# A change to a kernel

A Trainium2 kernel in Tile. Each change is traced through the code before it is run; then its result is given, and at the end why.

## The inputs

From the reference program:

~~~python
D_MODEL = 1024
BATCH = 1
SEQ = 512
DEPTH = 2
DEEPNORM_ALPHA = (2.0 * DEPTH) ** 0.25
DEEPNORM_BETA = (8.0 * DEPTH) ** -0.25
LN_EPS = 1e-5
N_ATTN_HEADS = 8
REL_BUCKETS = 32
REL_MAX_DIST = 2048
A_HEADS = 8
A_HEAD_DIM = D_MODEL // 16
A_WIDTH = A_HEADS * A_HEAD_DIM
A_PATTERNS = ((128, 1), (512, 4), (2048, 16))
A_BLOCK = 128
B_HEADS = 4
B_HEAD_DIM = D_MODEL // 8
B_WIDTH = B_HEADS * B_HEAD_DIM
B_CHUNK = 128
B_CONV = 4
AB_AQ = 0
AB_AK = AB_AQ + A_WIDTH
AB_AV = AB_AK + A_WIDTH
AB_BQ = AB_AV + A_WIDTH
AB_BK = AB_BQ + B_WIDTH
AB_BV = AB_BK + B_WIDTH
AB_BO = AB_BV + B_WIDTH
AB_BI = AB_BO + B_WIDTH
AB_BF = AB_BI + B_HEADS
AB_PROJ = AB_BF + B_HEADS
AB_MIX = A_WIDTH + B_WIDTH
C_HEADS = 8
C_GROUPS = 2
C_HPG = C_HEADS // C_GROUPS
C_HEAD_DIM = D_MODEL // 8
C_WIDTH = C_HEADS * C_HEAD_DIM
CMP_BLOCK = 32
CMP_STRIDE = 16
CMP_HIDDEN = 256
SLC_BLOCK = 64
SLC_TOP_N = 16
WIN = 512
C_QBLOCK = 64
C_OFF_KV = C_WIDTH
C_PROJ = C_OFF_GATE + 3 * C_HEADS
~~~

The reference program's inputs, by name, type and shape:

~~~text
x: float32 [1, 512, 1024]
rel_bias: float32 [32, 8]
ln_g: float32 [2, 2, 1024]
ln_b: float32 [2, 2, 1024]
ab_w_in: float32 [1, 1024, 3592]
ab_gate_b: float32 [1, 8]
ab_conv: float32 [1, 4, 1024]
ab_head_norm: float32 [1, 512]
ab_w_out: float32 [1, 1024, 1024]
c_w_in: float32 [1, 1024, 2584]
c_gate_b: float32 [1, 24]
c_cmp_pos: float32 [1, 2, 32, 128]
c_cmp_w1: float32 [1, 2, 4096, 256]
c_cmp_w2: float32 [1, 2, 256, 128]
c_w_out: float32 [1, 1024, 1024]
moe_wr_g: float32 [2, 1024, 4]
moe_br_g: float32 [2, 4]
moe_wr_e: float32 [2, 4, 1024, 4]
moe_br_e: float32 [2, 4, 4]
moe_w_gate: float32 [2, 16, 1024, 512]
moe_w_up: float32 [2, 16, 1024, 512]
moe_w_down: float32 [2, 16, 512, 1024]
~~~

## The kernel

This version passes the check below. Parts that the changes do not touch are left out, as marked.

~~~python
import math
from contextlib import ExitStack
import concourse.bass as bass
import concourse.tile as tile
from concourse import mybir
from concourse._compat import with_exitstack
F32 = mybir.dt.float32
F32R = mybir.dt.float32r
BF16 = mybir.dt.bfloat16
I32 = mybir.dt.int32
AF = mybir.ActivationFunctionType
OP = mybir.AluOpType
# ... lines 13 to 16 left out
S, D, P = 512, 1024, 128
NB = S // P
KT = D // P
E, H = 16, 512
# ... lines 21 to 30 left out
RING, RA, SPLITS = 9, 4, 4
def view(ap, offset, dims):
    return bass.AP(tensor=ap.tensor, offset=ap.offset + offset, ap=dims)
# ... lines 34 to 37 left out
class Stream:
    def __init__(self, k):
        self.k = k
        self.chunks = []
        self.raw = {}
# ... lines 43 to 48 left out
    def load(self, n, pool, queue=None, tag="raw", room=False):
        if n >= len(self.chunks) or n in self.raw:
            return
        queue = queue or self.k.nc.sync
        if tag == "raw":
            t = pool.tile([P, 4096], F32, name="raw")
            self.raw[n] = [t[:, q * 1024:(q + 1) * 1024] for q in range(4)]
            loads = [queue.dma_start(t[:, i * 2048:(i + 1) * 2048], self.chunks[n][:, i * 2048:(i + 1) * 2048])
                     for i in range(2)]
        else:
            self.raw[n] = [pool.tile([P, 1024], F32, name=tag) for _ in range(4)]
            loads = [queue.dma_start(t, self.chunks[n][:, q * 1024:(q + 1) * 1024])
                     for q, t in enumerate(self.raw[n])]
        for x in loads:
# ... lines 63 to 65 left out
            self.loads.append(x.ins)
    def high(self, n, q, engine=None):
        k = self.k
        h = k.split.tile([P, 1024], F32R, name="sh")
        r = self.raw[n][q]
# ... lines 71 to 75 left out
    def low(self, n, q, engine=None):
# ... lines 77 to 79 left out
        r = self.raw[n][q]
# ... lines 81 to 93 left out
def rsqrt(k, v, n, tag):
    nc = k.nc
    y = k.small.tile([P, n], F32, name=tag + "y", bufs=2)
# ... lines 97 to 101 left out
def ln_stats(k, x, st=None):
    nc = k.nc
    if st is None:
        st = k.small.tile([P, 2, 6], F32, name="lnst", bufs=2)
        for w in range(2):
            nc.vector.bn_stats(st[:, w], x[w])
    mv = k.small.tile([P, 2], F32, name="lnmv", bufs=2)
    nc.vector.bn_aggr(mv, st.rearrange("p a b -> p (a b)"))
    r = k.small.tile([P, 1], F32, name="lnr", bufs=2)
    nc.scalar.activation(r, mv[:, 1:2], AF.Sqrt, bias=k.eps)
    return mv, r
def ln_alone(k, x, t, gb, mv, r):
    nc = k.nc
    for w in range(2):
        c = slice(w * 512, w * 512 + 512)
        nc.vector.scalar_tensor_tensor(t[:, c], x[w], mv[:, 0:1], gb[:, 0, c], op0=OP.subtract, op1=OP.mult)
        if w == 0:
            nc.vector.reciprocal(r, r)
        nc.vector.scalar_tensor_tensor(t[:, c], t[:, c], r, gb[:, 1, c], op0=OP.mult, op1=OP.add)
def ln_scale(k, x, t, mv, r, shared=False):
# ... lines 122 to 125 left out
    b = k.small.tile([P, 1], F32, name="lnb", bufs=2)
# ... lines 127 to 129 left out
def ln_affine(k, t, gb, shared=False):
    nc = k.nc
    c = [slice(w * 512, w * 512 + 512) for w in range(2)]
    for w in range(2):
        nc.vector.tensor_tensor(t[:, c[w]], t[:, c[w]], gb[:, 0, c[w]], op=OP.mult)
    for w in range(2):
        eng = nc.vector if shared and w else nc.gpsimd
        eng.tensor_tensor(t[:, c[w]], t[:, c[w]], gb[:, 1, c[w]], op=OP.add)
# ... lines 138 to 140 left out
        self.before = {}
# ... lines 142 to 160 left out
def bank(k, name):
    return k.ps.tile([P, 512], F32, name=name, bufs={"acc": 2, "s": 2, "pt": 2, "x": 1, "o": 1}[name])
# ... lines 163 to 165 left out
def weights_blocks(k, n, xh, xl, evac):
    nc, st = k.nc, k.stream
    ps = {}
    def step(eb, part):
        q = part
        if part == 0:
            ps[eb] = bank(k, "acc")
# ... lines 173 to 182 left out
def tokens_blocks(k, n, xh, xl, evac):
    nc, st = k.nc, k.stream
    def step(tb):
        ps = bank(k, "acc")
# ... lines 187 to 202 left out
def out_blocks(k, n, yh, yl, evac, ahead=True, pairs=(), parted=False):
    nc, st = k.nc, k.stream
    banks = {}
    def step(tb, w, part=None):
        if not part:
            banks[tb, w] = bank(k, "acc")
        ps = banks[tb, w]
# ... lines 210 to 219 left out
    def pair(tb):
        ps = [bank(k, "acc") for _ in range(2)]
# ... lines 222 to 237 left out
def out_first(k, n, yh, yl, xsrc, tt):
# ... lines 239 to 242 left out
        nc.vector.scalar_tensor_tensor(t, t, ALPHA, ps, op0=OP.mult, op1=OP.add)
    def residual(j):
        tt.append(k.s["de"[j]].tile([P, 2, D], F32, name="s"))
        nc.gpsimd.dma_start(tt[j], view(xsrc, j * 256 * D, [[D, P], [P * D, 2], [1, D]]))
    return residual, out_blocks(k, n, yh, yl, evac, parted=True)
def out_second(k, n, yh, yl, tt, which, moe):
    nc = k.nc
    gb = k.s["a"].tile([P, 2, D], F32, name="s")
    nc.gpsimd.dma_start(gb, view(k.gb, which * 2 * D, [[0, P], [D, 2], [1, D]]))
    rows = [tt[tb // 2][:, tb % 2] for tb in range(NB)]
    st = {}
    def evac(tb, w, c, ps):
        nc.vector.tensor_tensor(rows[tb][:, c], rows[tb][:, c], ps, op=OP.add)
        if w == 0:
            st[tb] = k.small.tile([P, 2, 6], F32, name="lnst", bufs=2)
# ... lines 258 to 260 left out
    with k.order:
        for tb in range(NB + 1):
# ... lines 263 to 280 left out
            if tb:
                ln_affine(k, rows[tb - 1], gb, end)
# ... lines 283 to 285 left out
def small_proj(k, w, m, xh, xl):
# ... lines 287 to 291 left out
    ps = bank(k, "acc")
# ... lines 293 to 295 left out
def softmax(k, Pt, i, sp, bias, mul=None):
# ... lines 297 to 299 left out
    st = k.small.tile([P, 2], F32, name="smx", bufs=8)
# ... lines 301 to 308 left out
def turned(k, Pt, kb, halves=False):
    nc = k.nc
    n = 512 - P * kb
    pp = bank(k, "pt")
    for i in range(kb, NB):
        nc.tensor.transpose(pp[:, P * (i - kb):P * (i - kb) + P], Pt[:, POFF[i] + P * kb:POFF[i] + P * kb + P], k.ident)
    if halves and kb < NB - 1:
        pt = [k.w2.tile([P, 512], F32R, name="w2k") for _ in range(2)]
        nc.scalar.copy(pt[0][:, :n], pp[:, :n])
        nc.vector.tensor_tensor(pt[1][:, :n], pp[:, :n], pt[0][:, :n].bitcast(F32), op=OP.subtract)
        return pt
    pt = k.w2.tile([P, 512], F32, name="w2k")
    nc.scalar.copy(pt[:, :n], pp[:, :n])
    return pt
# ... lines 323 to 348 left out
def raw_halves(k):
    t = k.rawA.tile([P, 2, 4, S], F32R, name="raw")
    return t[:, 0], t[:, 1]
def bias_tables(k, a):
    nc = k.nc
    t = k.s["d"].tile([32, 4, NY], F32, name="s")
    rb = k.small.tile([32, 8], F32, name="rb")
    nc.gpsimd.dma_start(t[:, 0], a["oneh"])
    nc.gpsimd.dma_start(rb, a["rel_bias"])
    nc.gpsimd.dma_start(t[0:8, 1:3], view(a["radd"], 0, [[0, 8], [NY, 2], [1, NY]]))
# ... lines 359 to 364 left out
    for h in range(8):
        nc.gpsimd.dma_start(k.rows[h].rearrange("w p y -> p w y"), view(k.row, h * 2 * NY, [[0, P], [NY, 2], [1, NY]]))
def bias_tile(k, which, h):
    t = k.bt.tile([P, 512], F32, name="bt")
    k.nc.gpsimd.dma_start(t, view(k.rows[h], which * P * NY + P - 1, [[NY - 1, P], [1, 512]]))
    return t
def transposed(k, t, hi, lo=None, groups=(0, 1)):
    nc = k.nc
    n = t.shape[0]
    for g in groups:
        pp = k.ps.tile([P, 4, P], F32, name="pt", bufs=2)
# ... lines 376 to 380 left out
def mixer_ab(k, a, moe, prefetch):
    nc, st = k.nc, k.stream
    small = k.small
    ch = k.ch_ab
    def slot(n, shape=(P, 4, S), dtype=F32):
        return k.s[n].tile(list(shape), dtype, name="s")
    for n in ch[0:2]:
        t = k.rawA.tile([P, 4096], F32, name="raw")
        st.raw[n] = [t[:, q * 1024:(q + 1) * 1024] for q in range(4)]
    for q in range(4):
        for n in ch[0:2]:
            nc.sync.dma_start(st.raw[n][q], st.chunks[n][:, q * 1024:q * 1024 + 1024])
    st.load(ch[2], k.rawA)
    def loadnext(i):
        if i < len(ch):
            st.load(ch[i], k.rawA)
    cw = small.tile([P, 8, 4], F32, name="convw")
# ... lines 398 to 402 left out
    gbias = small.tile([36, 1], F32, name="gbias")
    nc.gpsimd.dma_start(gbias[0:4], view(a["ab_gate_b"], 0, [[1, 4], [1, 1]]))
    nc.gpsimd.dma_start(gbias[32:36], view(a["ab_gate_b"], 4, [[1, 4], [1, 1]]))
# ... lines 406 to 426 left out
    four = [bank(k, n) for n in ("acc", "acc", "s", "s")]
    with InOrder(k):
        for q in range(4):
            x = st.raw[ch[0]][q].rearrange("p (a b) -> p a b", a=2)
# ... lines 431 to 475 left out
    pc = k.ps.tile([P, 2, NB, 4], F32, name="pt", bufs=2)
    for tb in range(NB):
        nc.tensor.transpose(pc[:, 0, tb], li[:, tb * P:(tb + 1) * P], k.ident[:4, :4])
        nc.tensor.transpose(pc[:, 1, tb], t[:, tb * P:(tb + 1) * P], k.ident[:4, :4])
    cols = small.tile([P, 2, NB, 4], F32, name="gcols")
# ... lines 481 to 483 left out
    nc.gpsimd.dma_start(hgb, view(a["ab_head_norm"], 0, [[0, P], [1, 512]]))
# ... lines 485 to 492 left out
    def mlstm_head(h):
# ... lines 494 to 496 left out
        for sb in range(NB):
# ... lines 498 to 508 left out
            W.append(w)
        for tb in range(NB):
# ... lines 511 to 516 left out
    def mlstm_end():
        r = small.tile([P, 4, NB], F32, name="mr")
        mv = small.tile([P, 4, NB, 2], F32, name="mmv")
        bs = small.tile([P, 4, NB, 6], F32, name="mbs")
        v = small.tile([P, 4, NB], F32, name="mvv")
# ... lines 522 to 533 left out
        for tb in range(NB):
# ... lines 535 to 539 left out
    def mlstm_out(tb):
        pp = k.ps.tile([P, 4, P], F32, name="pt", bufs=2)
# ... lines 542 to 558 left out
    for tb in range(NB):
# ... lines 560 to 565 left out
    class Unit:
# ... lines 567 to 577 left out
        def turn(self, kb):
            return turned(k, self.Pt, kb) if kb < NB else None
# ... lines 580 to 598 left out
    k.right.close()
    prefetch(2)
    out_second(k, ch[9], [yx[0][:, j] for j in range(4)], [yx[1][:, j] for j in range(4)], tt, 0, moe)
def mixer_c(k, a, xs, pre, vv, moe, prefetch):
    nc, st = k.nc, k.stream
    small = k.small
# ... lines 605 to 607 left out
    def slot(n, shape=(P, 4, S), dtype=F32):
        return k.s[n].tile(list(shape), dtype, name="s")
    def loadnext(i):
        if i < len(ch):
            st.load(ch[i], k.rawA)
    wg = k.p5.tile([P, KT, 24], F32, name="p5")
    nc.gpsimd.dma_start(wg, a["cg"])
    gbias = small.tile([24, 1], F32, name="gbc")
    nc.gpsimd.dma_start(gbias, view(a["c_gate_b"], 0, [[1, 24], [1, 1]]))
    pos = small.tile([P, 2, 32], F32, name="cpos")
# ... lines 618 to 620 left out
    fold = small.tile([P, 64], F32, name="fold")
# ... lines 622 to 629 left out
    pg = k.ps.tile([P, NB, 24], F32, name="pt", bufs=2)
    for tb in range(NB):
        nc.tensor.transpose(pg[:, tb], gs[:, tb * P:(tb + 1) * P], k.ident[:24, :24])
    gates = small.tile([P, NB, 24], F32, name="gates")
# ... lines 634 to 637 left out
    for kv in range(2):
# ... lines 639 to 652 left out
        ps = bank(k, "acc")
# ... lines 654 to 666 left out
        pf = k.ps.tile([P, 2, 64], F32, name="pt", bufs=2)
# ... lines 668 to 679 left out
        if kv == 0:
            for hb in range(2):
                nc.tensor.matmul(pc[:, :62], w2[:, 0, hb], u[:, hb], start=hb == 0, stop=hb == 1)
            kc = small.tile([P, 2, 31], F32, name="kcmp")
            nc.vector.tensor_copy(kc, pc[:, :62].rearrange("p (g n) -> p g n", g=2))
        else:
            vc = small.tile([31, 2, P], F32, name="vcmp")
# ... lines 687 to 705 left out
    class Unit:
        def __init__(self, h, br):
            self.h, self.br, self.g = h, br, h // 4
        def scores(self, i):
            h, br = self.h, self.br
            if i == NB - 1:
                self.Pt = k.p5.tile([P, 1280], F32, name="p5")
                if br == 0:
                    head["bt"] = bias_tile(k, 1, h)
                    head["pc"] = small.tile([P, NB, 32], F32, name="pc", bufs=1)
# ... lines 716 to 726 left out
            s2 = small.tile([P, 2], F32, name="smc", bufs=4)
# ... lines 728 to 736 left out
        def turn(self, kb):
            if kb < NB:
                return turned(k, self.Pt, kb, True)
# ... lines 740 to 782 left out
    k.right.close()
    prefetch(2)
    out_second(k, ch[10], [yx[0][:, j] for j in range(4)], [yx[1][:, j] for j in range(4)], tt, 2, moe)
class Moe:
    def __init__(self, k, a, layer):
        self.k, self.a, self.layer = k, a, layer
        nc = k.nc
        self.h = k.hmid[layer]
        self.acc = k.hacc[layer]
        self.last = 3 * E - 2 + layer
        self.wr = k.keep.tile([P, KT, 20], F32, name="wr")
        nc.gpsimd.dma_start(self.wr, a["wr"][layer])
        self.br = k.keep.tile([P, 20], F32, name="br")
        nc.gpsimd.dma_start(self.br, view(a["br"], layer * 20, [[0, P], [1, 20]]))
        self.lg = k.keep.tile([P, NB, 5, 4], F32, name="lg")
        self.pay = k.keep.tile([P, NB, 16, 6], BF16, name="rpay")
        nc.gpsimd.memset(self.pay[:, :, :, 2:3], 0.0)
        for tb in range(NB):
            nc.gpsimd.tensor_copy(self.pay[:, tb, :, 0:2], mid(k.tok[:, tb], 16))
    def prepare(self):
        k, nc = self.k, self.k.nc
        gbt = k.small.tile([P, 2, KT], F32, name="gbt")
        nc.gpsimd.dma_start(gbt, self.a["gbt"][2 * self.layer])
# ... lines 806 to 825 left out
    def scaled(self, tb, t):
# ... lines 827 to 829 left out
        for w in range(2):
            c, ha = slice(w * 512, w * 512 + 512), self.ha[:, (2 * tb + w) % 3]
            nc.scalar.activation(ha, t[:, c], AF.Copy, scale=ALPHA)
            nc.sync.dma_start(self.acc[tb * P:(tb + 1) * P, c], ha)
    def route(self):
        k, nc = self.k, self.k.nc
        sm = k.small
# ... lines 837 to 854 left out
        pp = k.ps.tile([P, 8, 16], F32, name="pt", bufs=2)
        for tb in range(NB):
# ... lines 857 to 859 left out
        for tb in range(NB):
# ... lines 861 to 863 left out
        flags = k.keep.tile([P, 8], I32, name="rfl")
        ox = self.ox.rearrange("p a b -> p (a b)")
        over = ox[:, 124:188].rearrange("p (a e) -> p a e", a=4)
        def later():
            for i, most in enumerate(MOST):
                nc.vector.scalar_tensor_tensor(over[:, i], pp[:, 4], float(most), k.pow2, op0=OP.is_gt, op1=OP.mult)
            nc.vector.tensor_reduce(ox[:, 0:4], over, axis=AX.X, op=OP.add)
# ... lines 871 to 878 left out
            self.flags = {i: nc.values_load(flags[0:1, i:i + 1], engines=(pe, act, dve, pool), min_val=0,
                                            max_val=2 ** E - 1) for i in (0, 3)}
            self.many = {(x, i): nc.values_load(flags[0:1, i:i + 1], engines=(x,), min_val=0, max_val=2 ** E - 1)
# ... lines 882 to 901 left out
        for tb in range(NB):
# ... lines 903 to 914 left out
    def slots(self, e, r, pp, n):
        nc = self.k.nc
        idx, wt = self.got[e]
        if n == 1:
            nc.vector.tensor_scalar(idx[:, r:r + 2], pp, self.k.offs, None, op0=OP.add)
            return
        nc.vector.tensor_reduce(wt[:, r:r + 2], pp.rearrange("p (r a b) -> p r a b", r=2, a=2), axis=AX.X, op=OP.add)
        nc.vector.tensor_scalar(idx[:, r:r + 2], wt[:, r:r + 2, 0], self.k.offs, None, op0=OP.add)
    def place(self):
        return (self.k.small.tile([P, 4], I32, name="idx", bufs=8),
                self.k.small.tile([P, 4, 2], F32, name="wsl", bufs=8))
    def fetch(self, x, idx):
        self.k.nc.gpsimd.indirect_dma_start(out=x, out_offset=None, in_=self.h.rearrange("a (b c) -> (a b) c", b=2),
                                            in_offset=bass.IndirectOffsetOnAxis(ap=idx, axis=0),
                                            bounds_check=2 * S - 1, oob_is_err=False)
    def scatter(self, y, idx):
        return self.k.nc.gpsimd.indirect_dma_start(
            out=self.acc.rearrange("a (b c) -> (a b) c", b=2),
            out_offset=bass.IndirectOffsetOnAxis(ap=idx, axis=0), in_=y, in_offset=None,
            bounds_check=2 * S - 1, oob_is_err=False, compute_op=OP.add)
    def more_than(self, engine, i, e):
        if (engine, i, e) not in self.bit:
            self.bit[engine, i, e] = self.k.nc.snap(self.many[engine, i] & (1 << e))
        return self.bit[engine, i, e] > 0
    def if_more(self, engine, i, e, many, few=None):
        with self.k.tc.If(self.more_than(engine, i, e)) as c:
            many()
        if few:
            with c.Else():
                few()
    def turn(self, x, t):
        nc = self.k.nc
        for r in range(2):
            px = bank(self.k, "pt").rearrange("p (a b) -> p a b", a=4)
            for b in range(4):
                nc.tensor.transpose(px[:, b], x[:, r, b * P:b * P + P], self.k.ident)
            if r:
                nc.vector.tensor_copy(t[:, r], px)
            else:
                nc.scalar.copy(t[:, r], px)
    def up(self, ps, t, r, w):
        for kt in range(KT):
            i, b = divmod(kt, 4)
            for c in range(2):
                self.k.nc.tensor.matmul(ps[c * 64:c * 64 + 64], t[:, r, b, i * 64:i * 64 + 64],
                                        w[c][kt // 2][:, kt % 2 * 512:kt % 2 * 512 + 512], start=kt == 0,
                                        stop=kt == KT - 1)
    def none(self, ps):
        self.k.nc.tensor.matmul(ps, self.zeros[:, 0:P], self.zeros, start=True, stop=True)
    def gated(self, s, ps, weight):
        nc = self.k.nc
        nc.scalar.activation(s, ps[:, 0:256], AF.Silu)
        nc.vector.scalar_tensor_tensor(s, s, weight, ps[:, 256:512], op0=OP.mult, op1=OP.mult)
    def turn_hidden(self, s, h):
        nc = self.k.nc
        pp = bank(self.k, "x").rearrange("p (r a b) -> p r a b", r=2, a=2)
        for r in range(2):
            for b in range(2):
                nc.tensor.transpose(pp[:, r, b], s[:, r, b * P:b * P + P], self.k.ident)
        nc.scalar.copy(h, pp)
    def down(self, py, h, r, chunk):
        for q in range(4):
            c, b = divmod(q, 2)
            for w in range(2):
                self.k.nc.tensor.matmul(py[w * 64:w * 64 + 64], h[:, r, b, c * 64:c * 64 + 64],
                                        chunk[q][:, w * 512:w * 512 + 512], start=q == 0, stop=q == 3)
    def two_rounds(self, e, w, second):
        k, nc = self.k, self.k.nc
        x = self.more
        s = x[:, 0].rearrange("p (r a) -> p r a", r=2)
        idx, wt = self.got[e]
        t = self.xt.tile([P, 2, 4, P], F32, name="xm", bufs=1)
        self.turn(x, t)
        ps = [bank(k, "s") for _ in range(2)]
        self.up(ps[0], t, 0, w)
        second(lambda: self.up(ps[1], t, 1, w), lambda: self.none(ps[1]))
        for r in range(2):
            self.gated(s[:, r], ps[r], wt[:, 2 + r, 1:2])
        h = t[:, 0].rearrange("p (r a) b -> p r a b", r=2)
        self.turn_hidden(s, h)
        py = [bank(k, "s") for _ in range(2)]
        self.down(py[0], h, 0, w[2])
        second(lambda: self.down(py[1], h, 1, w[2]), lambda: self.none(py[1]))
        for r in range(2):
            if r:
                nc.vector.tensor_copy(x[:, r], py[r])
            else:
                nc.scalar.copy(x[:, r], py[r])
        for r in range(2):
            self.scatter(x[:, r], idx[:, 2 + r:3 + r])
    def beyond(self, e):
        k, nc = self.k, self.k.nc
        w = [k.stream.raw[c] for c in k.ch_moe[self.layer][3 * e:3 * e + 3]]
        over = nc.snap(self.flags[0] & (1 << e))
# ... lines 1009 to 1024 stand in the diff
                    self.slots(e, 2, pp, 6)
# ... lines 1026 to 1033 stand in the diff
        pool, tag = ((k.rawA, "raw") if r < RA else (k.moer, "raw") if r < RING - 2 else
                     (k.spare, "raw") if r == RING - 2 else (k.split, "sh"))
        ch = k.ch_moe[self.layer]
        k.stream.load(ch[m], pool, queue, tag, m >= RING)
    def reload(self, m):
        if m + RING < self.last:
            self.load(m + RING)
        elif m % RING >= RA and self.last + m % RING - RA < 3 * E:
            self.load(self.last + m % RING - RA)
    def run(self, following, finish):
        k, nc, st = self.k, self.k.nc, self.k.stream
        pe, act, dve, pool = ORDERED + (mybir.EngineType.Pool,)
        self.rows = [k.moe.tile([P, 2, 512], F32, name=f"rows{i}", bufs=1) for i in range(4)]
        self.more = self.rows[3]
        self.ox = k.moe.tile([P, 2, P], F32, name="hs", bufs=2)
        self.oho = k.early.tile([P, NB, 2 * P], BF16, name="oho", bufs=1)
        self.zeros = k.small.tile([P, 512], BF16, name="zeros")
        self.iota = k.small.tile([P, 2 * P], BF16, name="iota")
        self.xt = k.early
        self.got = {}
        self.oh, self.x, self.s = {}, {}, {}
        self.load(RING - 1)
        with k.order:
            nc.gpsimd.memset(self.zeros, 0.0)
            nc.vector.tensor_copy(self.iota.rearrange("p (r i s) -> p r i s", r=2, i=2),
                                  k.iota.rearrange("p (r s) -> p r s", r=2)[:, :, None].to_broadcast([P, 2, 2, 64]))
            later, weights = self.route()
            for e in range(2):
                self.got[e] = self.place()
                self.hot(e, False)
                pp = bank(k, "ox"[e])[:, 0:2]
                self.collect(e, self.oh[e], pp, 1)
                self.slots(e, 0, pp, 1)
                self.fetch_rounds(e)
            nc.gpsimd.memset(self.oho, 0.0)
            self.load(RING - 2, nc.gpsimd)
# ... lines 1070 to 1085 stand in the diff
        self.oh[e] = self.k.small.tile([P, NB, 2 * P], BF16, name="oh", bufs=2)
        self.one_hot(e, self.oh[e])
        if more:
            self.beyond_hot(e)
    def beyond_hot(self, e):
        self.if_more(ORDERED[2], 0, e, lambda: self.one_hot(e, self.oho, P))
    def find(self, e):
        pp = bank(self.k, "o")
        self.collect(e, self.oh[e], pp[:, 0:12], 6)
        self.collect(e, self.oho, pp[:, 12:24], 6)
        if e > 1:
            self.got[e] = self.place()
        self.slots(e, 0, pp[:, 0:12], 6)
        self.if_more(ORDERED[2], 0, e, lambda: self.slots(e, 2, pp[:, 12:24], 6))
    def fetch_rounds(self, e):
        x, idx = self.rows[e % 3], self.got[e][0]
        for r in range(2):
            self.fetch(x[:, r], idx[:, r:r + 1])
    def fetch_beyond(self, e):
        idx = self.got[e][0]
        def rounds():
            for r in range(2):
                self.fetch(self.more[:, r], idx[:, 2 + r:3 + r])
        self.if_more(mybir.EngineType.Pool, 0, e, rounds)
    def turned(self, e):
        self.x[e] = self.xt.tile([P, 2, 4, P], F32, name="xt", bufs=1)
        self.turn(self.rows[e % 3], self.x[e])
    def step(self, e, following):
        k, nc, st = self.k, self.k.nc, self.k.stream
        pe, act, dve, pool = ORDERED + (mybir.EngineType.Pool,)
        chunks = k.ch_moe[self.layer]
        n = e + 1
        final = e == E - 1
        def lows(*parts):
            for f in following:
# ... lines 1121 to 1145 stand in the diff
                nc.vector.tensor_tensor(t[:, 1, r], py, t[:, 0, r].bitcast(F32), op=OP.subtract)
            elif r:
                nc.vector.tensor_copy(y[r], py)
            else:
                nc.scalar.copy(y[r], py)
        if e >= 0:
# ... lines 1152 to 1166 stand in the diff
            self.if_more(pe, 1, n, lambda: self.up(ps[1], self.x[n], 1, w), lambda: self.none(ps[1]))
# ... lines 1168 to 1174 stand in the diff
            keep(1, py)
            if not final:
                k.tc.declare_no_dep(self.scatter(y[1], idx[:, 1:2]).ins, added.ins, reason="other tokens")
            if e + 4 < E:
                self.fetch_rounds(e + 4)
# ... lines 1180 to 1199 stand in the diff
                pp = bank(k, "pt")
                for tb in range(NB):
                    nc.tensor.matmul(pp[:, tb * P:tb * P + P], self.oh[E - 1][:, tb, r * P:r * P + P], ident,
                                     start=True, stop=True)
                nc.scalar.copy(self.t[:, 2048 + r * 512:2560 + r * 512], pp)
            for f in following:
                for q in range(4):
                    st.high(f, q)
    def load_back(self, *blocks, after=None):
        for tb in range(*blocks):
            x = self.k.nc.sync.dma_start(self.accs[:, tb], self.acc[tb * P:(tb + 1) * P, :])
            if after:
                self.k.tc.add_manual_dep(x.ins, after.name, mybir.DependencyInfo(
                    mybir.DependencyClass.NoSync, mybir.DependencyReason.DATA), reason="issue order")
    def tail(self, t, acc, gb, emit):
        k, nc = self.k, self.k.nc
        ps, stats, rows = {}, {}, {}
        alone = 0 if self.layer == 0 else NB - 1
        banks = (("s", "s"), ("x", "o")) + ((("s", "s"), ("x", "o")), (("acc", "acc"), ("pt", "pt")))[self.layer]
        by_pe = ((), (1, 2, 3))[self.layer]
        def back(tb):
            ps[tb] = [bank(k, n) for n in banks[tb]]
            for w in range(2):
                if tb in by_pe:
                    nc.tensor.matmul(ps[tb][w], k.ident, acc[:, tb, w * 512:w * 512 + 512], start=True, stop=False)
            for r in range(2):
                for half in range(2):
                    for w in range(2):
                        p, c = slice(w * 64, w * 64 + 64), half * 1024 + r * 512
                        o = 2048 + r * 512 + tb * P
                        nc.tensor.matmul(ps[tb][w], t[p, o:o + P], t[p, c:c + 512],
                                         start=r == half == 0 and tb not in by_pe, stop=r == half == 1)
        def add(tb):
            rows[tb] = ps[tb] if tb in by_pe else halves(acc[:, tb])
            if tb not in by_pe:
                for w in range(2):
                    nc.vector.tensor_tensor(rows[tb][w], rows[tb][w], ps[tb][w], op=OP.add)
        def scale(tb):
            if tb != alone:
                ln_scale(k, rows[tb], acc[:, tb], *stats[tb])
        def affine(tb):
            if tb == alone:
                ln_alone(k, rows[tb], acc[:, tb], gb, *stats[tb])
            else:
                ln_affine(k, acc[:, tb], gb)
        def stats_(tb):
            stats[tb] = ln_stats(k, rows[tb])
        first, rest, products, end = emit
        soon = self.layer == 0
        back(0)
        back(1)
        add(0)
        stats_(0)
        scale(0)
        back(2)
        if soon:
            affine(0)
            first(0, acc[:, 0])
        add(1)
        for tb in range(1, NB + 2):
            if tb < NB:
                stats_(tb)
            if soon and 1 < tb <= NB:
                first(tb - 1, acc[:, tb - 1])
            if tb < NB:
                scale(tb)
                if not soon and tb + 2 < NB:
                    back(tb + 2)
                if tb + 1 < NB:
                    add(tb + 1)
            if not soon and tb <= NB:
                affine(tb - 1)
                first(tb - 1, acc[:, tb - 1])
            if tb > 1:
                end(tb - 2)
            if tb <= NB:
                rest(tb - 1)
                if soon and tb < NB:
                    affine(tb)
                products(tb - 1)
# ... lines 1280 to 1282 left out
def trunk(ctx, tc, a, out, upto=4):
# ... lines 1284 to 1287 left out
    k.gb = a["gb"]
    k.stream = st = Stream(k)
    moe_aps = [[a["moe"][l, e, j] for e in range(E) for j in range(3)] for l in range(2)]
    k.ch_ab = st.add([a["xT"]] + [a["abw"][j] for j in range(7)] + [a["abo"][j] for j in range(2)])
    k.ch_moe = [st.add(moe_aps[0])]
# ... lines 1293 to 1295 left out
    k.ch_moe.append(st.add(moe_aps[1]))
    dram = ctx.enter_context(tc.tile_pool(name="dram", bufs=1, space=DRAM))
    k.hmid = [dram.tile([S, D], F32, name=f"hmid{i}") for i in range(2)]
    k.hacc = [dram.tile([S, D], F32, name=f"hacc{i}") for i in range(2)]
    k.h1 = dram.tile([S, D], F32, name="h1")
    k.row = dram.tile([8, 2, NY], F32, name="row")
    k.rows = [dram.tile([2, P, NY], F32, name=f"rows{h}") for h in range(8)]
    const = ctx.enter_context(tc.tile_pool(name="const", bufs=1))
    k.keep = ctx.enter_context(tc.tile_pool(name="keep", bufs=1))
    k.split = ctx.enter_context(tc.tile_pool(name="split", bufs=SPLITS))
    k.rawA = ctx.enter_context(tc.tile_pool(name="rawA", bufs=RA))
    k.ps = ctx.enter_context(tc.tile_pool(name="ps", bufs=1, space=PSUM))
    def pool(stack, name, bufs=1, side="left"):
        return stack.enter_context(tc.tile_pool(name=name, bufs=bufs, side=side, reuse_waits="tile"))
    def mixer_pools(tag, slots):
        left, right = ExitStack(), ExitStack()
        k.small = pool(left, "small" + tag)
        k.s = {n: pool(left, "slot" + n + tag) for n in slots}
        k.xa = pool(left, "xa" + tag)
        for n, b in (("ya", 1), ("e8", 1), ("p5", 2), ("w2", 5), ("bt", 2)):
            setattr(k, n, pool(right, n + tag, b, "right"))
        k.left, k.right = left, right
    def moe_raw(tag):
        k.right = ExitStack()
        k.moer = pool(k.right, "moer" + tag, RING - RA - 2, "right")
    def moe_pools(tag):
        k.left = ExitStack()
        k.small = pool(k.left, "smallm" + tag)
        k.moe = pool(k.left, "moe" + tag)
        k.early = pool(k.left, "early" + tag)
        k.spare = pool(k.left, "spare" + tag)
# ... lines 1327 to 1336 left out
    def close():
        k.left.close()
        k.right.close()
    mixer_pools("0", "abcde")
    jp = k.w2.tile([P, P], I32, name="w2k")
# ... lines 1342 to 1344 left out
    k.before = const.tile([P, P], BF16, name="before")
    nc.vector.tensor_scalar(k.before, jp, 0.0, None, op0=OP.is_ge)
# ... lines 1347 to 1350 left out
    k.pow2 = const.tile([P, E], F32, name="pow2")
    for e in range(E):
# ... lines 1353 to 1364 left out
    m0 = Moe(k, a, 0)
    mixer_ab(k, a, m0, prefetch(m0, "0"))
    k.left.close()
    if upto < 2:
        k.right.close()
        nc.sync.dma_start(out, k.hmid[0])
        return
    def second_gb(layer, slot):
        t = slot.tile([P, 2, D], F32, name="s")
        k.gb_load = nc.sync.dma_start(t, view(k.gb, (2 * layer + 1) * 2 * D, [[0, P], [D, 2], [1, D]])).ins
        return t
    def write(tb, t):
        for w in range(2):
            c = slice(w * 512, w * 512 + 512)
            nc.sync.dma_start(out[tb * P:(tb + 1) * P, c], t[:, c])
    to_out = (write,) + (lambda tb: None,) * 3
    x = {}
    def to_mixer_c():
        close()
        mixer_pools("1", SL)
        gb = second_gb(0, k.s["a"])
        x["s"] = [tuple(k.xa.tile([P, 4, S], F32R, name=n) for n in "hl"), raw_halves(k)]
        XH, XL = ([x["s"][kt // 4][i][:, kt % 4] for kt in range(KT)] for i in range(2))
        vv = x["vv"] = [k.s[n].tile([P, NB - 1, 512], F32R, name="s") for n in "bc"]
        vv.append(k.s["c"].tile([P, 512], F32, name="v"))
        pp, ps = {}, {}
        def first(tb, t):
            nc.gpsimd.dma_start(k.h1[tb * P:(tb + 1) * P, :], t)
            c = slice(tb * P, (tb + 1) * P)
            for g in range(2):
                pp[g] = k.ps.tile([P, 4, P], F32, name="pt", bufs=2)
                for j in range(4):
                    nc.tensor.transpose(pp[g][:, j], t[:, (4 * g + j) * P:(4 * g + j + 1) * P], k.ident)
                nc.scalar.copy(x["s"][g][0][:, :, c], pp[g])
        def rest(tb):
            c = slice(tb * P, (tb + 1) * P)
            for h, lo in x["s"]:
                g = 0 if h is x["s"][0][0] else 1
                nc.vector.tensor_tensor(lo[:, :, c], pp[g], h[:, :, c].bitcast(F32), op=OP.subtract)
        def products(tb):
            n = k.ch_c[0]
            c = slice(tb * P, (tb + 1) * P)
            ps[tb] = bank(k, "acc")
            for lo_part in range(2):
                for q in range(4):
                    h, lo = st.get(n, q)
                    for kt in (2 * q, 2 * q + 1):
                        e = slice(kt % 2 * 512, kt % 2 * 512 + 512)
                        if lo_part:
                            nc.tensor.matmul(ps[tb], XL[kt][:, c], h[:, e], start=False, stop=kt == KT - 1)
                        else:
                            nc.tensor.matmul(ps[tb], XH[kt][:, c], h[:, e], start=kt == 0, stop=False)
                            nc.tensor.matmul(ps[tb], XH[kt][:, c], lo[:, e], start=False, stop=False)
                    if lo_part and tb == NB - 1:
                        st.split(n + 1, q)
            if tb == 1:
                st.load(k.ch_c[1], k.rawA)
        def end(tb):
            if tb == NB - 1:
                nc.scalar.copy(vv[2], ps[tb])
            else:
                nc.scalar.copy(vv[0][:, tb], ps[tb])
                nc.vector.tensor_tensor(vv[1][:, tb], ps[tb], vv[0][:, tb].bitcast(F32), op=OP.subtract)
        return gb, (first, rest, products, end)
    moe_pools("0")
    if upto < 3:
        def fin():
            close()
            mixer_pools("1", SL)
            return second_gb(0, k.s["a"]), to_out
        m0.run(k.ch_c[:1], fin)
        return
    m0.run(k.ch_c[:1], to_mixer_c)
    for j in (2, 3):
        st.load(k.ch_c[j], k.rawA)
    m1 = Moe(k, a, 1)
    mixer_c(k, a, x["s"], [], x["vv"], m1, prefetch(m1, "1"))
    k.left.close()
    if upto < 4:
        k.right.close()
# ... lines 1445 to 1458 stand in the diff
    dist = S - 1 - y
    n = np.maximum(dist, 0)
    nf = np.maximum(n, 1).astype(np.float64)
    large = 16 + np.floor(np.log(nf / 16) / math.log(2048 / 16) * 16 + 1e-9).astype(np.int64)
    bucket = np.where(n < 16, n, np.minimum(large, 31))
    oneh = (np.arange(32)[:, None] == bucket[None]).astype(np.float32)
    count = (dist <= 128).astype(np.int64) + (dist % 4 == 0) + (dist % 16 == 0)
    count = np.where(dist >= 0, count, 0)
    ra = np.where(count > 0, -np.log(np.maximum(count, 1)), BIG)
    rc = np.where(dist >= 0, 0.0, BIG)
    return oneh, np.stack([ra, rc]).astype(np.float32)
def _layout(i):
    import numpy as np
    c = np.ascontiguousarray
    f = {n: np.asarray(v) for n, v in i.items()}
    def rows(w):
        return w.reshape(-1, P, w.shape[-1]).transpose(1, 0, 2)
    w = rows(f["ab_w_in"][0])
    cols = [1536, 2048, 2560, 3072, 0, 512, 1024]
    a = {
        "xT": c(rows(f["x"][0].T).reshape(P, 4096)),
        "x": c(f["x"][0]),
        "abw": c(np.stack([w[:, :, j:j + 512].reshape(P, 4096) for j in cols])),
        "abg": c(w[:, :, 3584:]),
        "abo": c(np.stack([rows(f["ab_w_out"][0][j:j + 512]).reshape(P, 4096) for j in (512, 0)])),
        "ab_gate_b": c(f["ab_gate_b"][0]),
        "convw": c(f["ab_conv"][0].T.reshape(8, P, 4).transpose(1, 0, 2)),
        "ab_head_norm": c(f["ab_head_norm"][0]),
        "rel_bias": c(f["rel_bias"]),
        "gb": c(np.stack([f["ln_g"].reshape(4, D), f["ln_b"].reshape(4, D)], 1)),
    }
    w = rows(f["c_w_in"][0])
    pick = [np.r_[1792:2048, 2304:2560], np.arange(1024, 1536), np.r_[1536:1792, 2048:2304], np.arange(0, 512),
            np.arange(512, 1024)]
    a["cw"] = c(np.stack([w[:, :, j].reshape(P, 4096) for j in pick]))
    a["cg"] = c(w[:, :, 2560:])
    a["cwo"] = c(np.stack([rows(f["c_w_out"][0][j:j + 512]).reshape(P, 4096) for j in (0, 512)]))
    a["c_gate_b"] = c(f["c_gate_b"][0])
    a["cpos"] = c(f["c_cmp_pos"][0].transpose(2, 0, 1))
    a["cw1"] = c(f["c_cmp_w1"][0].reshape(2, 2, 16, P, 256).transpose(0, 1, 3, 2, 4).reshape(4, P, 4096))
    a["cw2"] = c(f["c_cmp_w2"][0].reshape(2, 2, P, P).transpose(2, 0, 1, 3))
    wr = np.concatenate([f["moe_wr_g"], f["moe_wr_e"].transpose(0, 2, 1, 3).reshape(2, D, 16)], -1)
    a["wr"] = c(wr.reshape(2, KT, P, 20).transpose(0, 2, 1, 3))
    a["br"] = c(np.concatenate([f["moe_br_g"], f["moe_br_e"].reshape(2, 16)], -1))
    m = np.empty((2, E, 3, P, 4096), f["moe_w_gate"].dtype)
    for j, n in enumerate(("moe_w_gate", "moe_w_up")):
        v = f[n].reshape(2, E, KT, P, 2, 256).transpose(0, 1, 4, 3, 2, 5)
        m[:, :, 0:2].reshape(2, E, 2, P, KT, 2, 256)[:, :, :, :, :, j] = v
    m[:, :, 2] = f["moe_w_down"].reshape(2, E, 4, P, D).transpose(0, 1, 3, 2, 4).reshape(2, E, P, 4096)
    a["moe"] = m
    a["gbt"] = c(a["gb"].reshape(4, 2, KT, P).transpose(0, 3, 1, 2))
    a["oneh"], a["radd"] = _constants()
    return a
def kernel(**inputs):
    import concourse.bacc as _bacc
    import concourse.tile as _tile
    from concourse import mybir as _mybir
    from concourse.bass_utils import run_bass_kernel_spmd as _run
    nc = _bacc.Bacc("TRN2", target_bir_lowering=False, num_devices=1)
    arrays = _layout(inputs)
    a = {n: nc.dram_tensor(n, v.shape, _mybir.dt.from_np(v.dtype), kind="ExternalInput").ap()
         for n, v in arrays.items()}
    out = nc.dram_tensor("out", (S, D), F32, kind="ExternalOutput").ap()
    with _tile.TileContext(nc, schedule_with_timeline_sim=True) as tc:
        trunk(tc, a, out)
    r = _run(nc, [arrays], core_ids=[0])
    return r.results[0]["out"].reshape(1, S, D)
~~~

## The check

Each version is built for the chip and then run in the instruction-level simulator with its race detector on. The run must end, and the outputs must be finite and agree with the reference within bounds. A version can fail by a data race, a semaphore race, a deadlock, NaN or inf, wrong values, a read of memory that it has not written, or a refusal by the build. The simulator fills memory that was never written with NaN and refuses most reads of bytes that still belong to an earlier tile. Tile gives a tile its slot at its first write; tiles of one tag take their slots in the order in which the code first writes them, while other ready work may be reordered; a deadlock over slots is found when the kernel is built.

## Change 1, to the kernel above

~~~diff
--- before.py
+++ after.py
@@ -1009,16 +1009,17 @@
         with k.tc.If(over > 0, label=f"over{self.layer}_{e}"):
             self.two_rounds(e, w, lambda many, few: self.if_more(ORDERED[0], 2, e, many, few))
     def deep(self):
-        k, nc = self.k, self.k.nc
+        k, nc, got = self.k, self.k.nc, dict(self.got)
+        place = (k.small.tile([P, 4], I32, name="idxd"), k.small.tile([P, 4, 2], F32, name="wsld"))
         with k.tc.If(self.flags[3] > 0, label=f"deep{self.layer}"):
+            bufs = [self.accs.rearrange("p a b -> p (a b)"), k.spare.tile([P, 4096], F32, name="raw"),
+                    k.moer.tile([P, 4096], F32, name="raw")]
+            w = [[t[:, q * 1024:(q + 1) * 1024] for q in range(4)] for t in bufs]
             for e in range(E):
-                w = []
-                for c in k.ch_moe[self.layer][3 * e:3 * e + 3]:
-                    t = k.moer.tile([P, 4096], F32, name="raw")
+                for t, c in zip(bufs, k.ch_moe[self.layer][3 * e:3 * e + 3]):
                     nc.gpsimd.dma_start(t, k.stream.chunks[c])
-                    w.append([t[:, q * 1024:(q + 1) * 1024] for q in range(4)])
                 for j in range(2, 4):
-                    self.got[e] = self.place()
+                    self.got[e] = place
                     self.one_hot(e, self.oho, j * P)
                     pp = bank(k, "pt")[:, 0:12]
                     self.collect(e, self.oho, pp, 6)
@@ -1026,8 +1027,7 @@
                     for r in range(2):
                         self.fetch(self.more[:, r], self.got[e][0][:, 2 + r:3 + r])
                     self.two_rounds(e, w, lambda many, few: many())
-            for tb in range(2):
-                nc.gpsimd.dma_start(self.accs[:, tb], self.acc[tb * P:(tb + 1) * P, :])
+        self.got = got
     def load(self, m, queue=None):
         k = self.k
         r = m % RING if m < self.last else RA
@@ -1070,16 +1070,14 @@
             ex = later()
             self.turned(0)
             weights(ex)
-            for e in range(2):
-                self.beyond_hot(e)
-                self.find(e)
+            self.beyond_hot(0)
         self.order = InOrder(k, ORDERED + (pool,))
         with self.order:
             for e in range(-1, E):
                 self.step(e, following)
-            self.deep()
         gb, emit = finish()
-        self.load_back(2, NB, after=k.gb_load)
+        if not self.layer:
+            self.load_back(2, NB, after=k.gb_load)
         with self.order:
             self.tail(self.t, self.accs, gb, emit)
     def hot(self, e, more=True):
@@ -1121,25 +1119,25 @@
                 for q in range(*parts):
                     st.low(f, q)
         if e >= 0:
-            k.tc.mark_branch_hint_location(f"over{self.layer}_{e}", "LikelyTaken", [pe])
+            k.tc.mark_branch_hint_location(f"deep{self.layer}" if e == E - 2 else f"over{self.layer}_{e}",
+                                           "LikelyTaken", [pe])
+            if e + 4 < E:
+                self.find(e + 4)
             if final:
                 lows(0, 2)
             h = k.moe.tile([P, 2, 2, P], F32, name="hm", bufs=1)
             self.turn_hidden(self.s[e], h)
-            if e + 4 < E:
-                self.find(e + 4)
+            if n < E:
+                self.turned(n)
             if e + 5 < E:
                 self.hot(e + 5)
             down = st.raw[chunks[3 * e + 2]]
             idx = self.got[e][0]
             if final:
-                self.load_back(0, 2)
+                self.load_back(0, (2, NB)[self.layer])
                 t = self.t[:, 0:2048].rearrange("p (a r b) -> p a r b", a=2, r=2)
             else:
                 y = [k.moe.tile([P, 512], F32, name=f"y{r}", bufs=1) for r in range(2)]
-        else:
-            self.hot(2)
-            self.hot(3, False)
         def keep(r, py):
             if final:
                 nc.scalar.copy(t[:, 0, r], py)
@@ -1152,15 +1150,24 @@
             py = bank(k, "s")
             self.down(py, h, 0, down)
             keep(0, py)
+            if e == E - 2:
+                added = self.scatter(y[0], idx[:, 0:1])
         if n < E:
             w = [st.raw[c] for c in chunks[3 * n:3 * n + 2]]
             ps = [bank(k, "acc") for _ in range(2)]
             s = self.s[n] = k.moe.tile([P, 2, 256], F32, name="hs", bufs=2)
+            self.up(ps[0], self.x[n], 0, w)
+            if e < 0:
+                self.find(0)
+                self.hot(2, False)
             wt = self.got[n][1]
-            self.up(ps[0], self.x[n], 0, w)
             self.gated(s[:, 0], ps[0], wt[:, 0, 1:2])
         if e >= 0:
             self.beyond(e)
+            if e == E - 2:
+                self.accs = k.rawA.tile([P, NB, D], F32, name="raw")
+                self.t = k.rawA.tile([P, 4096], F32R, name="raw")
+                self.deep()
             self.reload(3 * e)
             self.reload(3 * e + 1)
         if n < E:
@@ -1168,7 +1175,7 @@
             self.fetch_beyond(n)
             self.gated(s[:, 1], ps[1], wt[:, 1, 1:2])
         if e >= 0:
-            if not final:
+            if e < E - 2:
                 added = self.scatter(y[0], idx[:, 0:1])
             py = bank(k, "s")
             self.if_more(pe, 1, e, lambda: self.down(py, h, 1, down), lambda: self.none(py))
@@ -1180,20 +1187,21 @@
             self.reload(3 * e + 2)
         if final:
             lows(2, 4)
-        if e + 2 < E:
-            self.turned(e + 2)
         if e < 0:
-            self.find(2)
-            self.beyond_hot(3)
-            self.find(3)
-            for m in (2, 3):
-                self.fetch_rounds(m)
-            self.hot(4)
+            for m in range(1, 4):
+                self.beyond_hot(m)
+                self.find(m)
+                if m > 1:
+                    self.fetch_rounds(m)
+                if m < 3:
+                    self.hot(m + 2, False)
+            self.beyond_hot(4)
         if e == E - 2:
-            self.accs = k.rawA.tile([P, NB, D], F32, name="raw")
             for f in following:
                 st.load(f, k.rawA)
-            self.t = k.rawA.tile([P, 4096], F32R, name="raw")
+            if self.layer:
+                self.gb = k.moer.tile([P, 4096], F32, name="raw")[:, 0:2 * D].rearrange("p (a b) -> p a b", a=2)
+                nc.sync.dma_start(self.gb, view(k.gb, 6 * D, [[0, P], [D, 2], [1, D]]))
             ident = k.small.tile([P, P], BF16, name="beats")
             nc.vector.tensor_copy(ident, k.ident)
             for r in range(2):
@@ -1445,14 +1453,13 @@
         nc.sync.dma_start(out, k.hmid[1])
         return
     def to_end():
-        close()
-        left = k.left = ExitStack()
-        k.small = pool(left, "smalle")
-        gb = second_gb(1, pool(left, "gbe"))
-        return gb, to_out
+        k.left.close()
+        k.left = ExitStack()
+        k.small = pool(k.left, "smalle")
+        return m1.gb, to_out
     moe_pools("1")
     m1.run([], to_end)
-    k.left.close()
+    close()
 def _constants():
     import numpy as np
     y = np.arange(NY)
~~~

### Trace

1. Hunks in order.
- `deep`: staging becomes `self.accs` (rawA), one `k.spare` tile and one `k.moer` tile. Index and weight tiles become `idxd`/`wsld`. `self.got` is saved and restored, and the reload of `accs[:, 0:2]` goes.
- `run`: `beyond_hot(0)` alone stays ahead of the steps. `deep()` leaves the end of the loop. The late `load_back(2, NB)` is for layer 0 only.
- `step` top: the hint label changes at e=14, `find(e + 4)` moves up, and `turned(n)` replaces `turned(e + 2)`. `load_back(0, (2, NB)[layer])` is new, and `hot(2)`/`hot(3)` leave.
- `step` middle: the scatter of `y[0]` at e=14 moves before `beyond`. `find(0)` and `hot(2, False)` come inside step -1. `accs`, `t` and `deep()` come at e=14.
- `step` end: a loop over m=1..3, and `self.gb` in moer for layer 1.
- `to_end`: only left is closed, and `m1.gb` is returned. The final close covers both sides.

2. Are `deep`'s three buffers free at e=14? The ring rule is r = m % 9: r 0..3 rawA, 4..6 moer (`RING - RA - 2` = 3 slots), 7 spare, 8 split. Expert 14 has chunks 42, 43, 44, so r = 6, 7, 8: moer, spare, split. `deep` follows `self.beyond(e)`, the last reader of 42 and 43. The later `down(py, h, 1, down)` reads 44, in split, which `deep` does not take.

3. moer, layer 0: `last` is 46. `reload(40)` gives r=4, load(46); `reload(41)` gives r=5, load(47); `reload(42)` would be 48, refused by `< 3 * E`. Holders are 46, 47 and `deep`'s tile in 42's slot: three of three. Expert 15 reads 45, 46 and 47, none overwritten. Layer 1: `last` is 47, `reload(40)` loads 47, `reload(41)` nothing. Holders are 47, `deep`'s tile and `self.gb`: three of three. 41 is last read by expert 13's second down, at the end of step 13. No wait cycle.

4. rawA has 4 slots. Layer 0: 36..39, then 45 in 36's slot. `accs`, the following chunk and `t` take those of 37, 38 and 39, last read by experts 12 and 13. Layer 1: 45 and 46 (46 % 9 = 1, below 47), with `accs` and `t` in the other two and nothing following. First-write order is `accs`, following chunk, `t`, and each slot's old readers precede it. Spare: 43 is the last r=7 chunk, because `reload(43)` gives 46+3 or 47+3, refused.

5. Can `deep` inside the loop spoil state that is still needed? It writes `self.oho`, whose last ordinary reader is `find(15)` at e=11. It writes `self.more`, which `fetch_beyond(15)` refills afterwards and `beyond(14)` has already read. `self.got = got` restores the real tiles before `fetch_beyond(n)`, and `wt` and `idx` were bound earlier. The single `place` is rewritten 32 times by the same traced accesses Tile orders. `slots(e, 2, pp, 6)` is in lines left out of the diff's context, but its quoted original writes columns 2:4, exactly what `two_rounds` reads. Closed.

6. If the `deep` branch is not taken, `accs` has no data from it. `load_back` then writes every block before `tail`: 0..3 in layer 1, and 0..1 plus 2..3 in layer 0. No unwritten read follows.

7. Engines inside the branch: `self.flags[3]` is loaded for pe, act, dve and pool. The body issues DMA through gpsimd only, so no engine lacks the register. Banks: `acc` holds `ps`; the body uses `pt`, `s` and `x`, with `py` already drained by `keep(0, py)`. `beyond` holds the same set at the same place.

8. One-hot order, with `oh` at 2 slots. oh0 and oh1 are written in `run`. In step -1 `find(0)` reads oh0, then `hot(2, False)` takes its slot. m=1: `beyond_hot(1)`, `find(1)` reads oh1, then `hot(3)`. m=2: `find(2)`, fetch, `hot(4)`. m=3: `find(3)`, fetch, then `beyond_hot(4)`. Step 0: `find(4)` reads oh4 and `oho` for 4; `hot(5)` takes oh3's slot and rewrites `oho` after it. Step 10: `find(14)`, `hot(15)`. Step 11: `find(15)`. `oho` always belongs to the expert about to be found, and no slot is claimed before its reader. `hot(2, False)` does not touch `oho`.

9. `find(0)` in step -1 comes after the first `up`. Are the weights there for `gated`? `wt = self.got[n][1]` and `gated(s[:, 0], ...)` follow it. `fetch_beyond(0)` also follows it. Closed.

10. `rows` and `xt`. Step 0: `turned(1)` reads rows[1], then `fetch_rounds(4)` writes rows[1]. Step 7: `turned(8)` reads rows[2], then `fetch_rounds(11)` writes rows[2]. Step 14: `turned(15)` reads rows[0], fetched at step 11. `fetch_rounds(3)` writes rows[0] after `turned(0)` in `run`. `xt` has one slot: x[e] was last read by the conditional `up` in step e-1, before `turned(e+1)`.

11. `added` at e=14 is bound before `beyond`, and `if e < E - 2` keeps it from being rebound. `declare_no_dep` drops the edge between two rounds of one expert, which hold different tokens. The Trainium skill's DMA page warns that an accumulate beside another access of the same bytes loses data; here the rows differ. `beyond` and `deep` scatters stand between them in program order and are tracked. How Tile joins the untaken branch is unseen, but ordinary steps have a conditional scatter between unconditional ones too.

12. `self.gb`: 16 KiB tile, `[:, 0:2048]` as (2, 1024). Offset `6 * D` equals the old `(2*1+1)*2*D`. moer stays open because `to_end` closes only left, and `close()` after `run` frees both. `m1` is bound before `to_end` runs. Layer 1 no longer needs `k.gb_load`; layer 0 still gets it from `second_gb`.

13. Does `load_back` see all contributions? At e=15 it is traced before `self.beyond(15)`, whose scatters go to `acc`. In layer 1 all four blocks are read early, so an expert 15 with overflow would lose those rows. Before the change, blocks 2 and 3 were read after it, and 0 and 1 were reread only under `deep`. This bites only when bit 15 of `flags[0]` is set in layer 1. `MOST` and part of the flag code are left out; `one_hot(e, self.oho, P)` suggests that `beyond` starts at rank 128 of one expert, against 512 tokens over 16 experts. The ordinary contribution of expert 15 reaches the output through `t` and the matmuls of `back` in `tail`. So this is a possible value error tied to routing; no printed line shows it taken. In layer 0, blocks 2 and 3 are still read late.

14. Space: `idxd` and `wsld` add 48 bytes per partition, and `gbe` goes. No bound is approached by a visible sum.

15. Weighing: slots, one-hot order, row reuse, restored `got` and the moved pools all close. The riskiest new access is `deep` filling `accs`, spare and moer during step 14; `self.beyond(e)` just before it ends the old readers. What remains is step 13, which depends on more than the usual number of tokens for expert 15. The forecast is a pass, with wrong values as the runner-up.

Verdict before the run: it passes the check (chance of passing: 77 in 100).

### Result

The version passed the check. It also gave the right result on a Trainium2 chip.

## Why change 1 passed

A near version deadlocked:

~~~text
DeadlockException: Deadlock detected!
Tile rpay_10763 (needed by I-10764, InstMemset from kernel.py::799) is waiting for a slot of tag 'rpay' (without tag= or offset=, a tile's tag is its name) of pool 'keep' (bufs=1); all of that tag's slots are held by rpay_163.
Tile raw_6695 (needed by I-6694, BassTileConditionalBlock from kernel.py::1013) is waiting for a slot of tag 'raw' (without tag= or offset=, a tile's tag is its name) of pool 'moer0' (bufs=3); only 2 of that tag's slots are held (by raw_6473, raw_6529), but this control-flow block can't start until as many are free as its body uses.
[cut]
~~~

From that version to this one:

~~~diff
--- before.py
+++ after.py
@@ -1010,14 +1010,15 @@
             self.two_rounds(e, w, lambda many, few: self.if_more(ORDERED[0], 2, e, many, few))
     def deep(self):
-        k, nc = self.k, self.k.nc
+        k, nc, got = self.k, self.k.nc, dict(self.got)
+        place = (k.small.tile([P, 4], I32, name="idxd"), k.small.tile([P, 4, 2], F32, name="wsld"))
         with k.tc.If(self.flags[3] > 0, label=f"deep{self.layer}"):
+            bufs = [self.accs.rearrange("p a b -> p (a b)"), k.spare.tile([P, 4096], F32, name="raw"),
+                    k.moer.tile([P, 4096], F32, name="raw")]
+            w = [[t[:, q * 1024:(q + 1) * 1024] for q in range(4)] for t in bufs]
             for e in range(E):
-                w = []
-                for c in k.ch_moe[self.layer][3 * e:3 * e + 3]:
-                    t = k.moer.tile([P, 4096], F32, name="raw")
+                for t, c in zip(bufs, k.ch_moe[self.layer][3 * e:3 * e + 3]):
                     nc.gpsimd.dma_start(t, k.stream.chunks[c])
-                    w.append([t[:, q * 1024:(q + 1) * 1024] for q in range(4)])
                 for j in range(2, 4):
-                    self.got[e] = self.place()
+                    self.got[e] = place
                     self.one_hot(e, self.oho, j * P)
                     pp = bank(k, "pt")[:, 0:12]
@@ -1027,4 +1028,5 @@
                         self.fetch(self.more[:, r], self.got[e][0][:, 2 + r:3 + r])
                     self.two_rounds(e, w, lambda many, few: many())
+        self.got = got
     def load(self, m, queue=None):
         k = self.k
@@ -1164,4 +1166,6 @@
             self.beyond(e)
             if e == E - 2:
+                self.accs = k.rawA.tile([P, NB, D], F32, name="raw")
+                self.t = k.rawA.tile([P, 4096], F32R, name="raw")
                 self.deep()
             self.reload(3 * e)
@@ -1194,8 +1198,6 @@
             self.beyond_hot(4)
         if e == E - 2:
-            self.accs = k.rawA.tile([P, NB, D], F32, name="raw")
             for f in following:
                 st.load(f, k.rawA)
-            self.t = k.rawA.tile([P, 4096], F32R, name="raw")
             if self.layer:
                 self.gb = k.moer.tile([P, 4096], F32, name="raw")[:, 0:2 * D].rearrange("p (a b) -> p a b", a=2)
~~~

The tightest place is `deep` inside step 14, while layer 0's ring still holds the last expert's chunks. `reload(40)` and `reload(41)` have put chunks 46 and 47 into moer, which has `RING - RA - 2` = 3 slots. Expert 15 reads both later in the in-order trace, so one slot is free when the block begins.

The near version's body took three tiles per expert with `t = k.moer.tile([P, 4096], F32, name="raw")`. Its message reports `moer0 (bufs=3)`, two slots held by raw_6473 and raw_6529 (likely 46 and 47), and a block that "can't start until as many are free as its body uses". The holders are released only by work after the block: a cycle. The rpay line is likely a consequence, since layer 1's tile waits for layer 0 to finish.

The line that removes the reported wait is `bufs = [self.accs.rearrange("p a b -> p (a b)"), k.spare.tile(...), k.moer.tile(...)]`, taken once outside the expert loop. It needs one moer slot (42's, after `beyond(14)`), the spare slot of 43, and `accs` in rawA, whose `tile()` call therefore had to come before `deep()`. The diff also takes `idxd` and `wsld` once and restores `self.got`; without that, `fetch_beyond(15)` would read `deep`'s index tile. The printed lines report no fault there. The deciding rule, as many of a tag's slots free at entry as the block's body uses, comes from the message.

The trace in hindsight. The forecast was right. Steps 2 to 4 decided it: one free moer slot against one tile in the body; the message confirms two held slots in layer 0. They counted slots without stating the block-entry rule.

Step 14, "add 48 bytes per partition", counts data only: 16 and 32 bytes, each padded to a multiple of 32, take 64.

No other number recounts wrong. Step 11 left the untaken-branch join unseen, and step 13 rested on left-out flag lines.

Step 13's doubt remains in the passing version: layer 1 reads all four blocks before `beyond(15)`. Its "only when bit 15 of `flags[0]` is set in layer 1" is too narrow: layer 0's `load_back(0, 2)` is traced before `beyond(15)` too, and the reread under `deep` is gone. No printed line shows whether the run had an overflowing expert 15. The earlier kernel also read blocks 0 and 1 early, rereading them only under `deep`. The pass settles the slot doubts, not that one.

To carry over. When a conditional block with tiles of its own moves into a running buffer ring, count, for each pool tag, the slots its body uses against those free at its entry, treating chunks still read after the block as held.
